# A change to a kernel

A Trainium2 kernel in raw Bass. Each change is traced through the code before it is run; then its result is given, and at the end why.

## The inputs

From the reference program:

~~~python
D_MODEL = 1024
BATCH = 1
SEQ = 1024
DEPTH = 1
CHUNK = 64
D_MIX = 2 * D_MODEL
SSD_WIDTH = D_MIX // 2
SSD_HEAD_DIM = 64
SSD_HEADS = SSD_WIDTH // SSD_HEAD_DIM
SSD_GROUPS = 2
SSD_STATE = 128
SSD_CONV = 4
SSD_XBC = SSD_WIDTH + 2 * SSD_GROUPS * SSD_STATE
ML_WIDTH = D_MIX - SSD_WIDTH
ML_HEADS = 8
ML_HEAD_DIM = ML_WIDTH // ML_HEADS
ML_CONV = 4
IN_COLS = (SSD_WIDTH + SSD_XBC + SSD_HEADS) + (4 * ML_WIDTH + 2 * ML_HEADS)
MOE_GROUPS = 4
EXPERTS_PER_GROUP = 8
N_EXPERTS = MOE_GROUPS * EXPERTS_PER_GROUP
TOP_K = 2
D_EXPERT = D_MODEL // 2
EPS = 1e-6
STAB_INIT = -1e30
HY_WIDTH = 512
HY_GROUPS = 8
HY_ORDER = 2
HY_EMB = 33
HY_BANDS = (HY_EMB - 1) // 2
HY_FILT_HIDDEN = 64
HY_FAST_DECAY = 0.3
HY_SLOW_DECAY = 1.5
HY_DECAY_TARGET = 1e-2
HY_MAX_DECAY = math.log(HY_DECAY_TARGET) / HY_FAST_DECAY
HY_MIN_DECAY = math.log(HY_DECAY_TARGET) / HY_SLOW_DECAY
HY_COLS = 3 * HY_WIDTH
RW_WIDTH = 512
RW_HEAD = 64
RW_HEADS = RW_WIDTH // RW_HEAD
RW_LORA_W = 64
def setup_inputs(seed=0):
    out = dict(first_inputs(seed))
    for name, value in second_inputs(seed + 1).items():
        if name != "x":
            out[name + "_2"] = value
    return out
def setup_inputs(seed=0):
    import zlib
    import numpy as np
    out = dict(_drawn_inputs(seed))
    spreads = {}
    factors = {'ssd_norm_w': 2.738,
     'ml_conv_b': 3.201,
     'ml_i_bias': 64.0,
     'ml_norm_w': 3.235,
     'router_g_b': 13.501,
     'router_e_b': 4.642,
     'rw_w2_2': 5.351,
     'rw_a0_2': 8.0,
     'rw_k_k_2': 25.177,
     'rw_k_a_2': 4.755,
     'rw_gn_w_2': 8.0,
     'rw_gn_b_2': 30.002,
     'ln1_b_2': 2.794,
     'ln2_b_2': 2.881,
     'norm2_w': 2.953,
     'hy_conv_b_2': 3.834,
     'hy_sin_freq_2': 3.174}
    for name, (base, spread) in spreads.items():
        noise = np.random.default_rng([zlib.crc32(name.encode()), seed]).standard_normal(out[name].shape)
        drawn = base * np.exp(spread * noise) if base else spread * noise
        out[name] = __import__('jax').numpy.asarray(drawn.astype(out[name].dtype))
    for name, factor in factors.items():
        out[name] = (out[name] * factor).astype(out[name].dtype)
    return out
~~~

## The kernel

This version passes the check below. Parts that the changes do not touch are left out, as marked.

~~~python
from contextlib import ExitStack
import numpy as np
import concourse.bass as bass
from concourse import mybir
F32 = mybir.dt.float32
U32 = mybir.dt.uint32
I32 = mybir.dt.int32
HALF = mybir.dt.float32r
ACT = mybir.ActivationFunctionType
ALU = mybir.AluOpType
AXX = mybir.AxisListType.X
P = 128
SEQ = 1024
D = 1024
NT = SEQ // P
BIG = 1e30
EPS = 1e-6
CHUNK = 128
# ... lines 19 to 38 left out
HY_W = 512
# ... lines 40 to 49 left out
NF = 2 * SEQ
START = 1
def past(n):
    return n + START
# ... lines 54 to 71 left out
class Stage:
# ... lines 73 to 79 left out
    def sb(self, name, shape, dt=F32):
        return self.stack.enter_context(self.nc.sbuf_tensor(f"{self.name}_{name}", shape, dt))
    def ps(self, name, shape, dt=F32):
        return self.stack.enter_context(self.nc.psum_tensor(f"{self.name}_{name}", shape, dt))
    def sem(self, name, soft=False):
        return Stage.semaphores.take(soft)
# ... lines 86 to 95 left out
def bc(ap, shape):
    return ap.to_broadcast(shape)
def products3(pe, out, l, r, k, kt):
    pe.matmul(out, l[1], r[0], start=(k == 0), stop=False)
    pe.matmul(out, l[0], r[1], start=False, stop=False)
    return pe.matmul(out, l[0], r[0], start=False, stop=(k == kt - 1))
# ... lines 102 to 104 left out
        p_t, ps, oT = s.ps("p_t", [n, 2, 512]), s.ps("ps", [P, NT, 64]), s.sb("oT", [n, SEQ])
        w_hi, w_lo = (s.sb(q, [P, kt, n], HALF) for q in ("w_hi", "w_lo"))
        split, multiplied, copied, done = (s.sem(q) for q in ("split", "multiplied", "copied", "done"))
# ... lines 108 to 130 left out
def gemm(nc, name, a_half, kt, segs, clear=None):
# ... lines 132 to 142 left out
    with Stage(nc, name) as s:
# ... lines 144 to 147 left out
        ps = s.ps("ps", [P, 8, NB])
# ... lines 149 to 155 left out
        stored = [s.sem(f"stored{b}") for b in range(2)]
        high, low, products, by_act, by_dve, cleared, summed, sigmoid, gated, shaped = (s.sem(n) for n in (
# ... lines 158 to 196 left out
            def split(j, q):
                if j < n_all:
                    act.wait_ge(w_in[q], past(16 * (j + 1)))
                    if j >= 2:
                        act.wait_ge(products, past(8 * (j - 1)))
                    act.activation(quarter(w_hi[:, j % 2], q), quarter(w_sb, q), ACT.Copy).then_inc(high, 1)
# ... lines 203 to 257 left out
            def split(j, q):
                if j < n_all:
                    v.wait_ge(high, past(NQ * j + q + 1))
                    v.tensor_tensor(quarter(w_lo[:, j % 2], q), quarter(w_sb, q), quarter(w_hi[:, j % 2], q),
                                    ALU.subtract).then_inc(low, 1)
# ... lines 263 to 337 left out
def project7(nc, name, x7, segs):
# ... lines 339 to 343 left out
    with Stage(nc, name) as s:
# ... lines 345 to 349 left out
        ps = s.ps("ps", [P, 2, 4, 512])
        w_in, par_in = ([s.sem(f"{n}{b}") for b in range(2)] for n in ("w_in", "par_in"))
        high, low, summed, product, p1_ok, u2_ok, u3_ok, c22, c11, c21, c12, begun, shaped, sigmoid, stored = (
            s.sem(n) for n in ("high", "low", "summed", "product", "p1_ok", "u2_ok", "u3_ok", "c22", "c11", "c21", "c12",
                               "begun", "shaped", "sigmoid", "stored"))
# ... lines 355 to 397 left out
            def split(n, i):
                if n < NG:
                    u = 7 * n + i
                    if i == 0:
                        act.wait_ge(w_in[n % 2], past(16 * (n // 2 + 1)))
                    if i == 1:
                        act.wait_ge(summed, past(n + 1))
                    if u >= RING:
                        act.wait_ge(product, past(u - RING + 1))
                    act.activation(ring(u)[0], raw_unit(n, i), ACT.Copy).then_inc(high, 1)
# ... lines 408 to 451 left out
            def split(n, i):
                if n < NG:
                    u = 7 * n + i
                    v.wait_ge(high, past(u + 1))
                    v.tensor_tensor(ring(u)[1], raw_unit(n, i), ring(u)[0], ALU.subtract).then_inc(low, 1)
# ... lines 457 to 514 left out
def gates(nc, small, dt_bias, a_log, i_bias, f_bias, ident, tab, row_tab, ends):
    H, M = SSD_H, ML_H
    with Stage(nc, "gates") as s:
# ... lines 518 to 521 left out
        one, keep = s.sb("one", [M, SEQ]), s.sb("keep", [H, SEQ])
# ... lines 523 to 525 left out
        b_in, pre, exped, w_ok, logd, a_exp, sp_ok, turned, a_sums, m_sums, a_rows, m_rows, back, out = (s.sem(k) for k in (
# ... lines 527 to 649 left out
def mixers(nc, conv, z, vo, row_tab, ends, tab, d_skip, ident, tri, ones, neg_mask, mixT):
    H, G, M, DH = SSD_H, SSD_G, ML_H, ML_D
    W, NX, HH = SSD_W, SSD_W // P, ML_H // 2
    with Stage(nc, "mix") as s:
# ... lines 654 to 664 left out
        p_b, p_c, p_d, p_e, p_f, p_g = (s.ps(n, [P, 512]) for n in ("p_b", "p_c", "p_d", "p_e", "p_f", "p_g"))
# ... lines 666 to 683 left out
        def _(sp):
            sp.dma_start(dsk[:, :], d_skip.partition_broadcast(P)).then_inc(c_in, 16)
            sp.dma_start(el[:, :, :], ends.partition_broadcast(P)).then_inc(c_in, 16)
            for j in range(NCH):
                b, at = j % 2, slice(j * CHUNK, j * CHUNK + CHUNK)
# ... lines 689 to 809 left out
        def _(act):
# ... lines 811 to 848 left out
            def take(j):
                at = slice(j * CHUNK, j * CHUNK + CHUNK)
# ... lines 851 to 882 left out
        def _(v):
# ... lines 884 to 914 left out
            def take(j):
                at = slice(j * CHUNK, j * CHUNK + CHUNK)
# ... lines 917 to 1011 left out
def transpose_in(nc, name, src, dst_t, ident, col0=0):
# ... lines 1013 to 1015 left out
        xt, ps = s.sb("xt", [P, NT, per * P]), s.ps("ps", [P, 8, 512])
        x_in, turned, by_act, by_dve = (s.sem(n) for n in ("x_in", "turned", "by_act", "by_dve"))
# ... lines 1018 to 1053 left out
def residual_norm(nc, name, x, w, ident, hT=None, alpha=1.0, add=None, bias=None, eps=EPS, sum_out=None,
                  y_out=None, also=()):
    layer = bias is not None
    with Stage(nc, name) as s:
# ... lines 1058 to 1060 left out
        ps = s.ps("ps", [P, 4, D // P, P])
        x_in = [s.sem(f"x_in{t}") for t in range(NT)]
        w_in, added, sums, mean_ok, squares, var_ok, root_ok, scaled, weighted, normed, turned, taken, by_act, out = (
# ... lines 1064 to 1095 left out
        def _(act):
# ... lines 1097 to 1112 left out
            def high(t):
# ... lines 1114 to 1119 left out
        def _(v):
# ... lines 1121 to 1145 left out
            def low(t):
                v.wait_ge(by_act, past(t + 1))
                v.tensor_tensor(hT[1][:, :, t * P:t * P + P], ps[:, t % 4], hT[0][:, :, t * P:t * P + P],
                                ALU.subtract).then_inc(taken, 1)
# ... lines 1150 to 1164 left out
        def _(pe):
            if hT is not None:
                for t in range(NT):
                    pe.wait_ge(normed, past(t + 1))
                    if t >= 4:
                        pe.wait_ge(taken, past(t - 3))
# ... lines 1171 to 1304 left out
def experts(nc, xs, ys, w_gate, w_up, w_down, tile_exp, ident):
    KD, KF = D // P, D_EXP // P
    with Stage(nc, "moe") as s:
# ... lines 1308 to 1316 left out
        x_in, stored = ([s.sem(f"{n}{b}") for b in range(2)] for n in ("x_in", "stored"))
        g_in, u_in, d_in = ([s.sem(f"{n}_in{q}") for q in range(2)] for n in "gud")
        turned, xt_hi, xt_lo, g_hi, g_lo, u_hi, u_lo, d_hi, d_lo, a_turned, at_hi, at_lo = (s.sem(n) for n in (
            "turned", "xt_hi", "xt_lo", "g_hi", "g_lo", "u_hi", "u_lo", "d_hi", "d_lo", "a_turned", "at_hi", "at_lo"))
        gated, upped, downed, sig, act_ok, y_act, y_dve = (s.sem(n) for n in (
# ... lines 1322 to 1376 left out
        def _(pe):
# ... lines 1378 to 1385 left out
            def step(j, b, k2, n_used):
# ... lines 1387 to 1394 left out
                mm.then_inc(gated, 1)
# ... lines 1396 to 1420 left out
        def _(act):
            for b in range(2):
                act.nop().then_inc(stored[b], 16)
            def high(sem_in, sem_hi, w, hi, n):
                m = w.shape[1] // 2
                for q in range(2):
                    act.wait_ge(sem_in[q], past(n))
                    act.activation(hi[:, q * m:q * m + m], w[:, q * m:q * m + m], ACT.Copy).then_inc(sem_hi, 1)
# ... lines 1429 to 1432 left out
            def step(j, b, k, n_used):
                first = isinstance(j, int) and j == 0
                act.wait_ge(gated, past(j + 1))
# ... lines 1436 to 1460 left out
        def _(v):
            v.wait_ge(xt_hi, past(1))
            v.tensor_tensor(xT_lo[:, :, :], p_x[:, :, :], xT_hi[:, :, :], ALU.subtract).then_inc(xt_lo, 1)
            def low(sem_hi, sem_lo, w, hi, lo, n):
# ... lines 1465 to 1489 left out
def combine_norm(nc, ys, gate2, slots, x, w, ident, hT, x14, x2, y_out, hy_w, hy_b, mu, par):
    nh, nr, n_par, ND = HY_COLS // P, RW_COLS // P, par.shape[0] // P, D // P
    with Stage(nc, "nf") as s:
        KH, NA = ND // 2, 4
        a, raw = s.sb("a", [P, NA, 2, D]), s.sb("raw", [P, 2, 2, ND, P])
# ... lines 1495 to 1497 left out
        ps = s.ps("ps", [P, 4, ND, P])
        got = [s.sem(f"got{t}", soft=True) for t in range(NT)]
        x_in = [s.sem(f"x_in{t}") for t in range(NT)]
        w_in, par_in, made, par_out, added, squares, var_ok, root_ok, normed, turned, by_act, kept, taken, mixed, high_ok, low_ok, out = (
            s.sem(n) for n in (
            "w_in", "par_in", "made", "par_out", "added", "squares", "var_ok", "root_ok", "normed", "turned", "by_act", "kept",
                               "taken", "mixed", "high_ok", "low_ok", "out"))
        block = s.block()
        def place(t, k):
            at = t % 2 * 512 + t // 2 * P
            return k, slice(at, at + P)
        def sides(n, half):
            o, b = slice(n * P, n * P + P), raw[:, n % 2]
# ... lines 1511 to 1523 left out
        def _(sp):
# ... lines 1525 to 1532 left out
            sp.wait_ge(made, past(1))
# ... lines 1534 to 1540 left out
        def _(pe):
            for t in range(NT):
                pe.wait_ge(normed, past(t + 1))
                if t >= 4:
                    pe.wait_ge(taken, past(t - 3))
# ... lines 1546 to 1549 left out
        def _(act):
# ... lines 1551 to 1556 left out
            def high(t):
                k, o = place(t, slice(KH if t % 2 else 0, ND))
# ... lines 1559 to 1562 left out
                act.activation(raw[:, t // 2 % 2, t % 2], ps[:, t % 4], ACT.Copy).then_inc(kept, 1)
# ... lines 1564 to 1567 left out
            for t in range(NT + 4):
                if t < NT:
                    square(t)
                if 2 <= t < NT + 2:
                    high(t - 2)
# ... lines 1573 to 1575 left out
        def _(v):
# ... lines 1577 to 1587 left out
            def low(t):
                k, o = place(t, slice(KH if t % 2 else 0, ND))
                v.wait_ge(kept, past(t + 1))
                v.wait_ge(by_act, past(t + 1))
                v.tensor_tensor(hT[1][:, k, o], ps[:, t % 4, k], hT[0][:, k, o], ALU.subtract).then_inc(taken, 1)
            def mix(n):
                b = raw[:, n % 2]
# ... lines 1595 to 1598 left out
            def low_sums(n):
                for i, ((src, to), (_, high)) in enumerate(zip(sides(n, 1), sides(n, 0))):
                    v.wait_ge(high_ok, past(3 * n + i + 1))
                    v.tensor_tensor(to, src, high, ALU.subtract).then_inc(low_ok, 1)
# ... lines 1603 to 1605 left out
            for k in range(3):
                v.tensor_copy(taps[:, 0:nh, k:k + 1], hw[:, k].unsqueeze(2))
            v.tensor_copy(taps[:, 0:nh, 3:4], hb[:, :].unsqueeze(2))
            for k in (0, 2):
                v.tensor_scalar(taps[:, nh:nh + nr, k:k + 1], m[:, :].unsqueeze(2), 0.5, None, ALU.mult)
            v.tensor_scalar(taps[:, nh:nh + nr, 1:2], m[:, :].unsqueeze(2), -1.0, 1.0, ALU.mult, ALU.add)
            v.drain()
            v.nop().then_inc(made, 1)
# ... lines 1614 to 1631 left out
HY_ORDER = (4, 0, 2, 6, 5, 3, 7, 1)
# ... lines 1633 to 1637 left out
def hy_mat(j, n):
    return n if j == 0 else 4 + 3 * (j - 1) + n
def hy_inv(j):
    return HY_INV.get(j, HY_INV[4])
def spread_time(v, w, z, before, made):
    def stt(out, a, c, b, op=ALU.add):
        return v.scalar_tensor_tensor(out, a, c, b, ALU.mult, op)
    def tt(out, a, b, op=ALU.add):
        return v.tensor_tensor(out, a, b, op)
    sub = ALU.subtract
    tt(w[:, 16:20], z[:, 0:4], z[:, 4:8], sub)
    tt(w[:, 20:24], z[:, 0:4], z[:, 4:8])
    v.drain()
    before(4)
    tt(w[:, 8:10], w[:, 17:21:3], w[:, 19:23:3], sub).then_inc(made, 1)
    before(5)
    tt(w[:, 10], w[:, 21], w[:, 23], sub)
    tt(w[:, 11], w[:, 17], w[:, 19])
    before(3)
    stt(w[:, 6:8], w[:, 18:23:4], -C4, z[:, 0:5:4])
    before(7)
    tt(w[:, 14:16], w[:, 20:22], w[:, 22:24])
    before(1)
    stt(w[:, 2:4], w[:, 18:23:4], C4, z[:, 0:5:4])
    v.drain()
    tt(w[:, 0], w[:, 14], w[:, 15])
    tt(w[:, 1], w[:, 14], w[:, 15], sub).then_inc(made, 1)
    stt(w[:, 4:6], w[:, 10:12], C4, w[:, 16:19:2]).then_inc(made, 1)
    stt(w[:, 12:14], w[:, 10:12], -C4, w[:, 16:19:2]).then_inc(made, 1)
    stt(w[:, 20:23:2], w[:, 17:24:6], T8, w[:, 19:22:2], sub)
    v.drain()
    stt(w[:, 10:12], w[:, 20:23:2], -C8, w[:, 6:8]).then_inc(made, 1)
    stt(w[:, 16:19:2], w[:, 19:22:2], T8, w[:, 17:24:6])
    v.drain()
    stt(w[:, 6:8], w[:, 20:23:2], C8, w[:, 6:8]).then_inc(made, 1)
    stt(w[:, 14:16], w[:, 16:19:2], -C8, w[:, 2:4]).then_inc(made, 1)
    v.drain()
    stt(w[:, 2:4], w[:, 16:19:2], C8, w[:, 2:4]).then_inc(made, 1)
# ... lines 1676 to 1710 left out
    tt(w[:, 11], w[:, 5], w[:, 4], sub)
    v.drain()
    tt(y(0, 4), w[:, 16:18], w[:, 3:7:3]).then_inc(done, 2)
    tt(y(2), w[:, 18], w[:, 19]).then_inc(done, 1)
    tt(y(6), w[:, 18], w[:, 19], sub).then_inc(done, 1)
    stt(w[:, 4:6], w[:, 14:16], C4, w[:, 1:10:8])
    stt(w[:, 20:22], w[:, 14:16], -C4, w[:, 1:10:8])
    tt(w[:, 12], w[:, 23], w[:, 22])
    tt(w[:, 13], w[:, 23], w[:, 22], sub)
    v.drain()
    stt(y(1, 7), w[:, 10:12], C8, w[:, 4:6]).then_inc(done, 2)
    stt(y(5), w[:, 12], -C8, w[:, 20]).then_inc(done, 1)
    stt(y(3), w[:, 13], -C8, w[:, 21]).then_inc(done, 1)
def hyena_spectrum(nc, net, window, w4, skip, table, spec, top):
    NH = 64
# ... lines 1726 to 1743 stand in the diff
            return 17 * (n // 2) + 9 * (n % 2) + idx + (1 if n % 2 == 0 and idx > 1 else 0) + extra
        def results(n, idx):
            return (0, 1) if n % 2 == 0 and HY_ORDER[idx] == 0 else (0,)
        @block.sync
        def _(sp):
            sp.dma_start(h[:, :], net).then_inc(got, 16)
# ... lines 1750 to 1756 stand in the diff
                    for extra in results(n, idx):
                        i = result(n, idx, extra)
                        sp.wait_ge(taken, past(i + 1))
                        sp.dma_start(top[n // 2] if extra else spec[n // 2, j, n % 2], o[:, i % 2]).then_inc(stored[i % 2], 16)
            for b in range(2):
# ... lines 1762 to 1865 stand in the diff
        def place(kind, i):
            return (4 + 2 * i if i < 4 else 8 + i) if kind else (i if i < 4 else 2 * i - 3)
        def bank(kind, i):
            return ps[place(kind, i) % 4]
# ... lines 1870 to 1877 stand in the diff
                        if c:
# ... lines 1879 to 1889 stand in the diff
            for n, t in enumerate(y_order):
                sp.wait_ge(result, past(n + 1))
                sp.dma_start(rows(out)[:, :, t * P:t * P + P], sT[:, :, t * P:t * P + P]).then_inc(stored, 16)
            sp.wait_ge(stored, past(16 * NT))
        @block.tensor
        def _(pe):
            for n, (src, got) in enumerate(((v_raw, v_in), (x_raw, x_in))):
                pe.wait_ge(got, past(16))
                for t in range(NT):
                    if n:
                        pe.wait_ge(z_dve if t % 2 else z_act, past(t // 2 + 1))
# ... lines 1901 to 1912 stand in the diff
                    pe.wait_ge(evac, past(8 * c - 3 + i))
# ... lines 1914 to 1925 stand in the diff
                    pe.wait_ge(evac, past(8 * c + {2: 1, 3: 2, 4: 3, 6: 4}[i]))
# ... lines 1927 to 1940 stand in the diff
                for i in range(4, 8):
                    back_again(c, i)
            for n, t in enumerate(y_order):
                pe.wait_ge(y_ok, past(8 + n + 1))
                for q in range(4):
                    mm = pe.transpose(ps[n // 2][:, n % 2, q * P:q * P + P], w[:, y_plane[t], q * P:q * P + P], ident)
                mm.then_inc(back, 1)
        @block.scalar
        def _(act):
            for n, (dst, ok) in enumerate(((z, z_act), (x, x_act))):
# ... lines 1951 to 1990 stand in the diff
                def before(j):
                    if c == 0 and j == HY_ORDER[0]:
                        v.wait_ge(turned, past(16))
# ... lines 1994 to 2032 stand in the diff
                    v.wait_ge(x_act, past(4))
                    v.drain()
                    for h in range(2):
                        g = v.tensor_tensor(z[:, 4 * h:4 * h + 4], z[:, 4 * h:4 * h + 4], x[:, 4 * h:4 * h + 4], ALU.mult)
                    g.then_inc(gated, 1)
                    v.drain()
                else:
                    gather_time(v, w, arrived, lambda a, b=None: w[:, y_plane[a]] if b is None else
                                w[:, y_plane[a]:y_plane[b] + 1:y_plane[b] - y_plane[a]], y_ok)
            v.wait_ge(g_in, past(16))
            for n, t in enumerate(y_order):
                v.wait_ge(back, past(n + 1))
                v.tensor_tensor(sT[:, :, t * P:t * P + P], ps[n // 2][:, n % 2].rearrange("p (q t) -> p q t", q=4),
                                gate_t[:, :, t * P:t * P + P], ALU.mult).then_inc(result, 1)
E05 = float(np.exp(-0.5))
RC = 64
NRC = SEQ // RC
RP = RW_W // P
def rw_prepare(nc, conv, w2, a2, g2, cols, ident, bd, sel, sel_t, vecs, vT, kT, gT, el):
    W, R0 = RW_W, HY_COLS
    with Stage(nc, "rp") as s:
# ... lines 2054 to 2062 left out
        ends, rest = s.sb("ends", [P, NRC, 1]), s.sb("rest", [P, RP])
# ... lines 2064 to 2067 left out
        stored = [[s.sem(f"stored{b}{d}") for d in range(2)] for b in range(2)]
        (nl, sq_ok, stat, root, inv, low_w, low_a, low_g, spread, sums, sg_ok, a_ok, g_ok, pad, c_ok, y_ok, m_ok, e1_ok, e2_ok,
         e3_ok, kk_ok, q_ok, kd_ok, t2_ok, vec_ok, bonus_ok, el_ok) = (s.sem(n) for n in (
             "nl", "sq_ok", "stat", "root", "inv", "low_w", "low_a", "low_g", "spread", "sums", "sg_ok", "a_ok", "g_ok",
             "pad", "c_ok", "y_ok", "m_ok", "e1_ok", "e2_ok", "e3_ok", "kk_ok", "q_ok", "kd_ok", "t2_ok", "vec_ok",
# ... lines 2073 to 2083 left out
        def _(sp):
# ... lines 2085 to 2101 left out
            for p in range(RP):
                for d in range(2):
                    n = 2 * p + d
                    ev, od = slice(p * P, p * P + 64), slice(p * P + 64, p * P + P)
# ... lines 2106 to 2116 left out
        def _(pe):
# ... lines 2118 to 2126 left out
            for p in range(RP):
                o = slice(p * P, p * P + P)
# ... lines 2129 to 2162 left out
        def _(act):
# ... lines 2164 to 2175 left out
            for p in range(RP):
# ... lines 2177 to 2192 left out
                for d in range(2):
                    act.activation(m[:, d], a[:, d], ACT.Identity, scale=col(1, p), bias=rest[:, p:p + 1]).then_inc(m_ok, 1)
# ... lines 2195 to 2202 left out
                act.wait_ge(y_ok, past(p + 1))
# ... lines 2204 to 2214 left out
        def _(v):
# ... lines 2216 to 2220 left out
            v.tensor_scalar(rest[:, :], cols_t[:, 1], -1.0, 1.0, ALU.mult, ALU.add).then_inc(pad, 1)
            v.drain()
            for p in range(RP):
# ... lines 2224 to 2238 left out
                v.tensor_tensor(c[:, 1], c[:, 1], bc(ends[:, :, :], [P, NRC, RC + 1]), ALU.subtract).then_inc(y_ok, 1)
# ... lines 2240 to 2266 left out
def rw_scan(nc, vecs, vT, el, sc_mask, p_mask, ident, yT):
    NL, ND = 6, 2 * RP
    half = [slice(0, 64), slice(64, P)]
    with Stage(nc, "rs") as s:
# ... lines 2271 to 2279 left out
        (turned, v_turned, p0_done, scored, mv_done, level, z_done, u_done, s_done, y_done, bk_ok, v_ok, u_ok, mv_ok, lv_q,
         lv_p0, lv_p1, p0_ok, sc_ok, x1_ok, lv_dve, zs_ok, s_ok, y_ok) = (s.sem(n) for n in (
             "turned", "v_turned", "p0_done", "scored", "mv_done", "level", "z_done", "u_done", "s_done", "y_done", "bk_ok",
             "v_ok", "u_ok", "mv_ok", "lv_q", "lv_p0", "lv_p1", "p0_ok", "sc_ok", "x1_ok", "lv_dve", "zs_ok", "s_ok", "y_ok"))
# ... lines 2284 to 2309 left out
        def _(pe):
# ... lines 2311 to 2377 left out
            def ask(j):
# ... lines 2379 to 2384 left out
                if j:
                    pe.wait_ge(y_ok, past(2 * j))
# ... lines 2387 to 2472 left out
        def _(v):
# ... lines 2474 to 2508 left out
            def updated(j):
# ... lines 2510 to 2517 left out
                for d in range(2):
                    k, t = slice(d * RP, d * RP + RP), RC * chunk(d, j)
                    if j < NRC // 2:
                        v.tensor_copy(yT[:, :, t:t + RC], p_y[:, k]).then_inc(y_ok, 1)
                    else:
                        v.tensor_tensor(yT[:, :, t:t + RC], yT[:, :, t:t + RC], p_y[:, k], ALU.add).then_inc(y_ok, 1)
# ... lines 2524 to 2543 left out
        c_in, means, centred, squares, stat, var_ok, root, inv, spread, scaled, biased, done, stored = (s.sem(n) for n in (
            "c_in", "means", "centred", "squares", "stat", "var_ok", "root", "inv", "spread", "scaled", "biased", "done", "stored"))
# ... lines 2546 to 2623 left out
def mixed_outputs(nc, sources, weights, gates_t, m_half):
    KT, NJ = RW_W // P, D // P
    with Stage(nc, "yo") as s:
# ... lines 2627 to 2630 left out
        ps = s.ps("ps", [P, 2, 2, SEQ])
        z_in, w_in, gate_in = ([s.sem(f"{n}{b}") for b in range(2)] for n in ("z_in", "w_in", "gate_in"))
        z_high, z_low, w_high, w_low, first, second, gated, mixed, m_high, m_low = (s.sem(n) for n in (
# ... lines 2634 to 2675 left out
            def split(j):
                if j < NJ:
                    act.wait_ge(w_in[j % 2], past(32 * (j // 2 + 1)))
                    if j >= 2:
                        act.wait_ge(second, past(j - 1))
                    act.activation(w_hi[:, j % 2], w_raw[:, j % 2], ACT.Copy).then_inc(w_high, 1)
# ... lines 2682 to 2692 left out
        def _(v):
            def split(j):
                if j < NJ:
                    v.wait_ge(w_high, past(j + 1))
                    v.tensor_tensor(w_lo[:, j % 2], w_raw[:, j % 2], w_hi[:, j % 2], ALU.subtract).then_inc(w_low, 1)
            def rest(j):
                v.wait_ge(m_high, past(j + 1))
                v.tensor_tensor(m_half[1][:, j], m[:, j % 2], m_half[0][:, j], ALU.subtract).then_inc(m_low, 1)
# ... lines 2701 to 2719 left out
def product_norm(nc, name, half, w_half, raw, w_src, x, w, bias, alpha, ident, y_out):
    KT = D // P
    with Stage(nc, name) as s:
# ... lines 2723 to 2727 left out
        ps, pt = s.ps("ps", [P, 2, D]), s.ps("pt", [P, 2, D // P, P])
        w_in, x_in, out = ([s.sem(f"{n}{b}") for b in range(2)] for n in ("w_in", "x_in", "out"))
        c_in, high, low, done, added, sums, mean_ok, squares, var_ok, root_ok, normed, turned, by_act, by_dve, kept, mixed, mixed_high, mixed_low = (
# ... lines 2731 to 2859 left out
def ffn_up(nc, x7, w_gate, w_up, raw, spare, hid):
    KH, NG = D // P // 2, 2 * (FFN_H // 256)
    RING = 10
    with Stage(nc, "fu") as s:
# ... lines 2864 to 2869 left out
        ps = s.ps("ps", [P, 2, 4, 512])
        w_in, stored = ([s.sem(f"{n}{b}") for b in range(2)] for n in ("w_in", "stored"))
        high, low, summed, product, p1_ok, u2_ok, u3_ok, c22, c11, c21, c12, silu, gated = (s.sem(n) for n in (
# ... lines 2873 to 2901 left out
        def _(pe):
            for n in range(NG):
                for i in range(7):
# ... lines 2905 to 2914 left out
                    hi, lo = ring(u)
# ... lines 2916 to 2924 left out
            def split(n, i):
                if n < NG:
                    u = 7 * n + i
                    if i == 0:
                        act.wait_ge(w_in[n % 2], past(16 * (n // 2 + 1)))
                    if i == 1:
                        act.wait_ge(summed, past(n + 1))
                    if u >= RING:
                        act.wait_ge(product, past(u - RING + 1))
                    act.activation(ring(u)[0], raw_unit(n, i), ACT.Copy).then_inc(high, 1)
# ... lines 2935 to 2958 left out
            def split(n, i):
                if n < NG:
                    u = 7 * n + i
                    v.wait_ge(high, past(u + 1))
                    v.tensor_tensor(ring(u)[1], raw_unit(n, i), ring(u)[0], ALU.subtract).then_inc(low, 1)
# ... lines 2964 to 3023 left out
def gemm_deep(nc, name, aT, w_src, out, n_out=4, factor=None):
    KT = aT.shape[1]
    with Stage(nc, name) as s:
# ... lines 3027 to 3029 left out
        ps = s.ps("ps", [P, NT, 512])
# ... lines 3031 to 3033 left out
        stored = [s.sem(f"stored{b}") for b in range(n_out)]
        used, done, by_act, by_dve, w_high, w_low, high, low = (s.sem(n) for n in (
# ... lines 3036 to 3085 left out
            def split(n):
                if n < 2 * NL:
                    act.wait_ge(w_in[n % 2], past(16 * (n // 2 + 1)))
                    act.activation(w_hi[:, n % 2], w[:, n % 2], ACT.Copy).then_inc(w_high, 1)
# ... lines 3090 to 3107 left out
            def split(n):
                if n < 2 * NL:
                    v.wait_ge(w_high, past(n + 1))
                    v.tensor_tensor(w_lo[:, n % 2], w[:, n % 2], w_hi[:, n % 2], ALU.subtract).then_inc(w_low, 1)
# ... lines 3112 to 3125 left out
class FilterNet:
# ... lines 3127 to 3132 left out
    HALF = (slice(0, 64), slice(64, 128))
# ... lines 3134 to 3138 left out
        self.ft, self.wa, self.wb, self.wc = (s.sb(n, shape) for n, shape in (
            ("net_ft", [self.EMB, SEQ]), ("net_wa", [self.EMB, NH]), ("net_wb", [P, NH]), ("net_wc", [P, NH])))
        self.bb, self.sf = s.sb("net_bb", [P, 3]), s.sb("net_sf", [P, 3])
        self.h, self.k, self.m = (s.sb(f"net_{n}", [P, 512]) for n in "hkm")
        self.ps = s.ps("net_ps", [P, 512])
# ... lines 3144 to 3192 left out
def deep_norm(nc, name, aT, w_src, x, w, out, passes, alpha=1.0, bias=None, eps=EPS, factor=None, sum_out=None, room=None,
# ... lines 3194 to 3198 left out
    with Stage(nc, name) as s:
# ... lines 3200 to 3224 left out
        stored = [s.sem("stored")] if n_r == NT else [s.sem(f"stored{b}") for b in range(n_r)]
        n_out = len(stored)
        summed = [s.sem(f"summed{b}") for b in range(n_r)] if sum_out is not None else None
        c_in = s.sem("c_in")
        w_high, w_low, a_high, a_low, used, done, added, sums, mean_ok, squares, var_ok, root_ok, normed = (
# ... lines 3230 to 3355 left out
        def _(act):
            def split(n):
                p, k = unit(n)
                o, m = side(n)
                free(act, n)
                act.wait_ge(w_in[n % NR], past(16 * (n // NR + 1)))
                act.activation(w_hi[:, n % NB], w_raw[:, n % NR], ACT.Copy).then_inc(w_high, 1)
                if stream:
                    act.wait_ge(a_in[n % NR], past(16 * (n // NR + 1)))
                f = {} if factor is None else dict(scale=fac[:, k:k + 1])
                act.activation(a_hi[:, n % NB, 0:m], left(n), ACT.Copy, **f).then_inc(a_high, 1)
# ... lines 3367 to 3385 left out
            def high(t):
# ... lines 3387 to 3422 left out
            def split(n):
                p, k = unit(n)
                o, m = side(n)
                v.wait_ge(w_high, past(n + 1))
                v.tensor_tensor(w_lo[:, n % NB], w_raw[:, n % NR], w_hi[:, n % NB], ALU.subtract).then_inc(w_low, 1)
                v.wait_ge(a_high, past(n + 1))
                if factor is None:
                    v.tensor_tensor(a_lo[:, n % NB, 0:m], left(n), a_hi[:, n % NB, 0:m], ALU.subtract).then_inc(a_low, 1)
                else:
                    v.scalar_tensor_tensor(a_lo[:, n % NB, 0:m], left(n), fac[:, k:k + 1], a_hi[:, n % NB, 0:m],
                                           ALU.mult, ALU.subtract).then_inc(a_low, 1)
# ... lines 3434 to 3500 left out
def constants():
# ... lines 3502 to 3509 left out
    at = np.arange(P) % 64
# ... lines 3511 to 3523 left out
    ahead, back, weight = [], [], 2.0 / NF
    for j in range(8):
        if j == 0:
# ... lines 3527 to 3531 left out
            extra = [s0, c0n]
# ... lines 3533 to 3544 left out
    lo, hi = np.log(1e-2) / 1.5, np.log(1e-2) / 0.3
# ... lines 3546 to 3558 left out
def halves(nc, own, name):
    return [own.enter_context(nc.sbuf_tensor(f"{name}_{half}", [P, D // P, SEQ], HALF)) for half in ("hi", "lo")]
# ... lines 3561 to 3606 left out
            x14, xm2 = ([own2.enter_context(nc.sbuf_tensor(f"x2T_{name}_{half}", [P, n, 512], HALF)) for half in ("hi", "lo")]
                        for name, n in (("sum14", D // P), ("sum2", D // P // 2)))
# ... lines 3609 to 3618 left out
def second_layer(nc, A, C, scratch, x2, conv2, gates2, net, out):
    spec, top = scratch("spec", [2, NT, 2, P, HY_W]), scratch("top", [2, P, HY_W])
# ... lines 3621 to 3636 left out
    with ExitStack() as own:
# ... lines 3638 to 3640 left out
        with ExitStack() as own2:
            raw = own2.enter_context(nc.sbuf_tensor("x3T_raw", [P, D // P, SEQ], F32))
# ... lines 3643 to 3651 left out
    made = {}
# ... lines 3653 to 3658 left out
        C = {n: ctx.enter_context(nc.sbuf_tensor(f"k_{n}", [P, P], F32))[:, :] for n in names}
# ... lines 3660 to 3701 left out
~~~

## The check

Each version is built for the chip and then run in the instruction-level simulator with its race detector on. The run must end, and the outputs must be finite and agree with the reference within bounds. A version can fail by a data race, a semaphore race, a deadlock, NaN or inf, wrong values, a read of memory that it has not written, or a refusal by the build. The simulator fills memory that was never written with NaN and refuses most reads of bytes that still belong to an earlier tile. The race detector takes semaphore waits and drains, with what follows from them, as order. Queue order serves between TensorE's matmuls and transposes, except in the row-tile case below; on another engine it does not order a compute instruction's write after an earlier compute instruction's read, whatever the distance. It also counts as data races, when nothing orders them, two engines on one PSUM bank and 32-partition quadrant, reads included; two matmuls from different row tiles of one tiling mode into one bank and quadrant; and two Pool instructions in which different Q7 cores both read or both write the same 16 partitions, the cores being counted from each operand's start partition. A wait on an engine's compute instruction covers its earlier compute instructions. Most reads of SBUF or PSUM bytes last written under another tensor's name are refused, padding included.

## Change 1, to the kernel above

~~~diff
--- before.py
+++ after.py
@@ -1726,18 +1726,16 @@
     half = [slice(0, NH), slice(NH, P)]
     NM = HY_MATS_F
     with Stage(nc, "hf") as s:
-        w, f, win = s.sb("w", [P, 24, HY_W]), s.sb("f", [P, NT, HY_W]), s.sb("win", [P, NT, HY_W])
-        hi, lo = (s.sb(n, [P, 16, HY_W], HALF) for n in ("hi", "lo"))
-        tb_hi, tb_lo = (s.sb(n, [P, NM, P], HALF) for n in ("tb_hi", "tb_lo"))
+        w, f, win = s.sb("w", [P, 2, 24, HY_W]), s.sb("f", [P, NT, HY_W]), s.sb("win", [P, NT, HY_W])
+        tb = s.sb("tb", [P, NM, P])
         wp, o, sk = s.sb("wp", [P, 2, 2, HY_W]), s.sb("o", [P, 2, HY_W]), s.sb("sk", [1, 2, HY_W])
         h = s.sb("h", [P, 512])
-        p_f, p_o = [s.ps(f"p_f{b}", [P, 2, HY_W]) for b in range(2)], [s.ps(f"p_o{b}", [P, HY_W]) for b in range(4)]
+        p_f, p_o = [s.ps(f"p_f{b}", [P, 2, HY_W]) for b in range(3)], [s.ps(f"p_o{b}", [P, HY_W]) for b in range(2)]
         got, got4, win_in, table_in = (s.sem(n) for n in ("got", "got4", "win_in", "table_in"))
         stored = [s.sem(f"stored{b}") for b in range(2)]
-        summed, filt, windowed, made, high, low, multiplied, taken, tab_high, tab_low = (s.sem(n) for n in (
-            "summed", "filt", "windowed", "made", "high", "low", "multiplied", "taken", "tab_high", "tab_low"))
+        summed, filt, windowed, made, multiplied, taken = (s.sem(n) for n in (
+            "summed", "filt", "windowed", "made", "multiplied", "taken"))
         block = s.block()
-        raw = w[:, 0:7].rearrange("p a b -> p (a b)")[:, 0:NM * P].rearrange("p (a b) -> p a b", b=P)
         w4_raw = f[:, 0:4].rearrange("p (o d) n -> p o d n", d=2)
         N_OUT = 2 * (2 * NT + 1)
         def result(n, idx, extra=0):
@@ -1750,7 +1748,7 @@
             for r in half:
                 sp.dma_start(w4_raw[r], w4.rearrange("p (o d n) -> p o d n", o=2, d=2)).then_inc(got4, 16)
             sp.dma_start(sk[:, :, :], skip.rearrange("(a o) n -> a o n", a=1)).then_inc(got4, 16)
-            sp.dma_start(raw, table).then_inc(table_in, 16)
+            sp.dma_start(tb[:, :, :], table).then_inc(table_in, 16)
             sp.dma_start(win[:, :, :], window).then_inc(win_in, 16)
             for n in range(4):
                 for idx, j in enumerate(HY_ORDER):
@@ -1762,104 +1760,86 @@
                 sp.wait_ge(stored[b], past(16 * (N_OUT // 2)))
         @block.tensor
         def _(pe):
-            def filters(n):
-                for c in range(4):
-                    if 4 * n + c >= 2:
-                        pe.wait_ge(windowed, past(4 * n + c - 1))
+            def filters(n, chunks):
+                for c in chunks:
+                    i = 4 * n + c
+                    if i >= 3:
+                        pe.wait_ge(windowed, past(i - 2))
                     for q in range(2):
                         t = HY_KEEP[2 * c + q]
                         r, at = half[t // 4], (t % 4) * P
-                        mm = pe.matmul(p_f[c % 2][:, q], h[r, at:at + P], wp[r, n // 2, n % 2], start=True, stop=True)
+                        mm = pe.matmul(p_f[i % 3][:, q], h[r, at:at + P], wp[r, n // 2, n % 2], start=True, stop=True)
                     mm.then_inc(filt, 1)
             def transform(n):
                 for idx, j in enumerate(HY_ORDER):
-                    pe.wait_ge(low, past(8 * n + idx + 1))
+                    pe.wait_ge(made, past(8 * n + idx + 1))
                     for extra in results(n, idx):
                         i = result(n, idx, extra)
-                        if i >= 4:
-                            pe.wait_ge(taken, past(i - 3))
+                        if i >= 2:
+                            pe.wait_ge(taken, past(i - 1))
                         mats = [hy_mat(j, q) for q in HY_FWD[j][2 * (n % 2):2 * (n % 2) + 2]]
                         if extra:
                             mats = (HY_MATS + 1, 1)
                         elif j == 0 and n % 2:
                             mats = (HY_MATS, 3)
                         for q in range(2):
-                            mm = products3(pe, p_o[i % 4][:, :], [t[:, mats[q]] for t in (tb_hi, tb_lo)],
-                                           [t[:, 2 * j + q] for t in (hi, lo)], q, 2)
+                            mm = pe.matmul(p_o[i % 2][:, :], tb[:, mats[q]], w[:, n % 2, 2 * j + q], start=(q == 0), stop=(q == 1))
                         mm.then_inc(multiplied, 1)
             pe.wait_ge(got, past(16))
             pe.wait_ge(summed, past(1))
-            filters(0)
-            pe.wait_ge(tab_low, past(1))
+            filters(0, range(4))
+            pe.wait_ge(table_in, past(16))
             for n in range(4):
                 if n + 1 < 4:
-                    filters(n + 1)
+                    filters(n + 1, range(3))
                 transform(n)
+                if n + 1 < 4:
+                    filters(n + 1, (3,))
         @block.scalar
         def _(act):
-            def keep(i):
+            for i in range(N_OUT):
                 act.wait_ge(multiplied, past(i + 1))
                 if i >= 2:
                     act.wait_ge(stored[i % 2], past(16 * (i // 2)))
-                act.activation(o[:, i % 2], p_o[i % 4][:, :], ACT.Copy).then_inc(taken, 1)
-            act.wait_ge(table_in, past(16))
-            act.activation(tb_hi[:, :, :], raw, ACT.Copy).then_inc(tab_high, 1)
-            for n in range(5):
-                for idx, j in enumerate(HY_ORDER):
-                    if n:
-                        for extra in results(n - 1, idx):
-                            keep(result(n - 1, idx, extra))
-                    if n < 4:
-                        act.wait_ge(made, past(8 * n + idx + 1))
-                        act.activation(hi[:, 2 * j:2 * j + 2], w[:, 2 * j:2 * j + 2], ACT.Copy).then_inc(high, 1)
+                act.activation(o[:, i % 2], p_o[i % 2][:, :], ACT.Copy).then_inc(taken, 1)
         @block.vector
         def _(v):
             v.wait_ge(got4, past(48))
             v.tensor_tensor(wp[:, :, 0], w4_raw[:, :, 0], w4_raw[:, :, 1], ALU.add)
             v.tensor_tensor(wp[:, :, 1], w4_raw[:, :, 0], w4_raw[:, :, 1], ALU.subtract).then_inc(summed, 1)
-            v.wait_ge(tab_high, past(1))
-            v.tensor_tensor(tb_lo[:, :, :], raw, tb_hi[:, :, :], ALU.subtract).then_inc(tab_low, 1)
             v.wait_ge(win_in, past(16))
             v.wait_ge(summed, past(1))
             for n in range(4):
                 for c in range(4):
                     v.wait_ge(filt, past(4 * n + c + 1))
-                    v.tensor_tensor(f[:, 2 * c:2 * c + 2], p_f[c % 2][:, :, :], win[:, 2 * c:2 * c + 2], ALU.mult
+                    v.tensor_tensor(f[:, 2 * c:2 * c + 2], p_f[(4 * n + c) % 3][:, :, :], win[:, 2 * c:2 * c + 2], ALU.mult
                                     ).then_inc(windowed, 1)
                 v.drain()
                 if n % 2 == 0:
                     v.tensor_tensor(f[0:1, 0], f[0:1, 0], sk[:, n // 2], ALU.add)
                     v.drain()
                 def before(j):
-                    if n == 0:
-                        v.wait_ge(tab_low, past(1))
-                if n:
-                    v.wait_ge(low, past(8 * n))
-                spread_time(v, w, f, before, made)
-                for idx, j in enumerate(HY_ORDER):
-                    o2 = slice(2 * j, 2 * j + 2)
-                    v.wait_ge(high, past(8 * n + idx + 1))
-                    v.tensor_tensor(lo[:, o2], w[:, o2], hi[:, o2], ALU.subtract).then_inc(low, 1)
+                    if n >= 2 and j == HY_ORDER[0]:
+                        v.wait_ge(multiplied, past(result(n - 2, 7) + 1))
+                spread_time(v, w[:, n % 2], f, before, made)
+                v.drain()
 def hyena(nc, conv, spec, top, f_table, i_table, ident, sT, out):
-    C = 2
+    C, NS = 2, 4
     NM = HY_MATS
     with Stage(nc, "hc") as s:
         w, x = s.sb("w", [P, 24, HY_W]), s.sb("x", [P, NT, HY_W])
-        hi, lo = (s.sb(n, [P, 16, HY_W], HALF) for n in ("hi", "lo"))
-        ft_hi, ft_lo, it_hi, it_lo = (s.sb(n, [P, NM, P], HALF) for n in ("ft_hi", "ft_lo", "it_hi", "it_lo"))
-        sp_, tp = s.sb("sp", [P, 2, 2, HY_W]), s.sb("tp", [P, HY_W])
+        ft, it = (s.sb(n, [P, NM, P]) for n in ("ft", "it"))
+        y = s.sb("y", [P, 8, 2, HY_W])
+        sp_, tp = s.sb("sp", [P, NS, 2, HY_W]), s.sb("tp", [P, HY_W])
         ps = [s.ps(f"ps{b}", [P, 2, HY_W]) for b in range(4)]
         f_in, i_in, v_in, x_in, g_in = (s.sem(n) for n in ("f_in", "i_in", "v_in", "x_in", "g_in"))
-        s_in, top_in = [s.sem(f"s_in{b}") for b in range(2)], s.sem("top_in")
-        (turned, z_act, z_dve, x_act, x_dve, ft_high, ft_low, it_high, it_low, made, a_high, a_low, forward, prod,
-         y_high, y_low, inverse, evac, y_ok, gated, back, result, stored) = (s.sem(n) for n in (
-             "turned", "z_act", "z_dve", "x_act", "x_dve", "ft_high", "ft_low", "it_high", "it_low", "made", "a_high", "a_low",
-             "forward", "prod", "y_high", "y_low", "inverse", "evac", "y_ok", "gated", "back", "result", "stored"))
+        s_in, top_in = [s.sem(f"s_in{b}") for b in range(NS)], s.sem("top_in")
+        turned, z_act, z_dve, x_act, x_dve, made, forward, prod, inverse, evac, y_ok, gated, back, result, stored = (
+            s.sem(n) for n in ("turned", "z_act", "z_dve", "x_act", "x_dve", "made", "forward", "prod", "inverse", "evac",
+                               "y_ok", "gated", "back", "result", "stored"))
         block = s.block()
         z = sT[:, :, :].rearrange("p a b -> p (a b)").rearrange("p (k n) -> p k n", n=HY_W)
         gate_t = x[:, :, :].rearrange("p a b -> p (a b)").rearrange("p (q t) -> p q t", q=4)
-        raw = w[:, 16:23].rearrange("p a b -> p (a b)")[:, 0:NM * P].rearrange("p (a b) -> p a b", b=P)
-        i_raw = w[:, 0:7].rearrange("p a b -> p (a b)")[:, 0:NM * P].rearrange("p (a b) -> p a b", b=P)
         v_raw, x_raw = (w[:, 8 * b:8 * b + 8].rearrange("p a b -> p (a b)").rearrange("p (q t) -> p q t", q=4) for b in range(2))
         y_plane = {0: 0, 4: 2, 2: 7, 6: 8, 1: 14, 7: 15, 5: 22, 3: 23}
         y_order = (0, 4, 2, 6, 1, 7, 5, 3)
@@ -1870,8 +1850,8 @@
         @block.sync
         def _(sp):
             sp.dma_start(v_raw, rows(conv[0:HY_W, :])).then_inc(v_in, 16)
-            sp.dma_start(raw, f_table).then_inc(f_in, 16)
             sp.dma_start(x_raw, rows(conv[HY_W:2 * HY_W, :])).then_inc(x_in, 16)
+            sp.dma_start(ft[:, :, :], f_table).then_inc(f_in, 16)
             for c in range(C):
                 for i, j in enumerate(HY_ORDER):
                     if i == 1:
@@ -1879,11 +1859,10 @@
                             sp.wait_ge(prod, past(2))
                         sp.dma_start(tp[:, :], top[c]).then_inc(top_in, 16)
                     if c == 0 and i == 2:
-                        sp.wait_ge(a_low, past(8))
-                        sp.dma_start(i_raw, i_table).then_inc(i_in, 16)
-                    if 8 * c + i >= 2:
-                        sp.wait_ge(prod, past(8 * c + i - 1))
-                    sp.dma_start(sp_[:, i % 2], spec[c, j].rearrange("s p n -> p s n")).then_inc(s_in[i % 2], 16)
+                        sp.dma_start(it[:, :, :], i_table).then_inc(i_in, 16)
+                    if 8 * c + i >= NS:
+                        sp.wait_ge(prod, past(8 * c + i - NS + 1))
+                    sp.dma_start(sp_[:, i % NS], spec[c, j].rearrange("s p n -> p s n")).then_inc(s_in[i % NS], 16)
                 if c == 0:
                     sp.wait_ge(gated, past(1))
                     sp.dma_start(gate_t, rows(conv[2 * HY_W:3 * HY_W, :])).then_inc(g_in, 16)
@@ -1901,12 +1880,12 @@
                     for q in range(4):
                         mm = pe.transpose(ps[t // 2][:, t % 2, q * P:q * P + P], src[:, q, t * P:t * P + P], ident)
                     mm.then_inc(turned, 1)
-            pe.wait_ge(ft_low, past(1))
+            pe.wait_ge(f_in, past(16))
             pe.wait_ge(x_act, past(4))
             pe.wait_ge(x_dve, past(4))
             def ahead(c, i):
                 j = HY_ORDER[i]
-                pe.wait_ge(a_low, past(8 * c + i + 1))
+                pe.wait_ge(made, past(8 * c + i + 1))
                 if i >= 4:
                     pe.wait_ge(prod, past(8 * c + (2, 4, 5, 6)[i - 4]))
                 elif c:
@@ -1914,12 +1893,12 @@
                 mats = HY_FWD[j]
                 for part in range(2):
                     for q in range(2):
-                        mm = products3(pe, bank(0, i)[:, part], [t[:, hy_mat(j, mats[2 * part + q])] for t in (ft_hi, ft_lo)],
-                                       [t[:, 2 * j + q] for t in (hi, lo)], q, 2)
+                        mm = pe.matmul(bank(0, i)[:, part], ft[:, hy_mat(j, mats[2 * part + q])], w[:, 2 * j + q],
+                                       start=(q == 0), stop=(q == 1))
                 mm.then_inc(forward, 1)
             def back_again(c, i):
                 j = HY_ORDER[i]
-                pe.wait_ge(y_low, past(8 * c + i + 1))
+                pe.wait_ge(prod, past(8 * c + i + 1))
                 if i in (0, 1, 5, 7):
                     pe.wait_ge(prod, past(8 * c + {0: 1, 1: 3, 5: 7, 7: 8}[i]))
                 else:
@@ -1927,14 +1906,14 @@
                 mats = hy_inv(j)
                 for part in range(2):
                     for q in range(2):
-                        mm = products3(pe, bank(1, i)[:, part], [t[:, hy_mat(j, mats[2 * part + q])] for t in (it_hi, it_lo)],
-                                       [t[:, 2 * j + q] for t in (hi, lo)], q, 2)
+                        mm = pe.matmul(bank(1, i)[:, part], it[:, hy_mat(j, mats[2 * part + q])], y[:, i, q],
+                                       start=(q == 0), stop=(q == 1))
                 mm.then_inc(inverse, 1)
             for c in range(C):
                 for i in range(4):
                     ahead(c, i)
                 if c == 0:
-                    pe.wait_ge(it_low, past(1))
+                    pe.wait_ge(i_in, past(16))
                 for i in range(4):
                     back_again(c, i)
                     ahead(c, i + 4)
@@ -1951,40 +1930,19 @@
                 for t in range(0, NT, 2):
                     act.wait_ge(turned, past(8 * n + t + 1))
                     act.activation(dst[:, HY_KEEP[t]], ps[t // 2][:, 0], ACT.Copy).then_inc(ok, 1)
-                if n == 0:
-                    act.wait_ge(f_in, past(16))
-                    act.activation(ft_hi[:, :, :], raw, ACT.Copy).then_inc(ft_high, 1)
-            def split(c, i):
-                j = HY_ORDER[i]
-                act.wait_ge(prod, past(8 * c + i + 1))
-                b = 20 + 2 * (i % 2)
-                act.activation(hi[:, 2 * j:2 * j + 2], w[:, b:b + 2], ACT.Copy).then_inc(y_high, 1)
             def keep(c, i):
                 j = HY_ORDER[i]
                 act.wait_ge(inverse, past(8 * c + i + 1))
                 act.activation(w[:, 2 * j:2 * j + 2], bank(1, i)[:, :, :], ACT.Copy).then_inc(evac, 1)
             for c in range(C):
-                for i, j in enumerate(HY_ORDER):
-                    act.wait_ge(made, past(8 * c + i + 1))
-                    act.activation(hi[:, 2 * j:2 * j + 2], w[:, 2 * j:2 * j + 2], ACT.Copy).then_inc(a_high, 1)
-                for i in range(10):
-                    if i < 8:
-                        split(c, i)
-                    if c == 0 and i == 0:
-                        act.wait_ge(i_in, past(16))
-                        act.activation(it_hi[:, :, :], i_raw, ACT.Copy).then_inc(it_high, 1)
-                    if i >= 2:
-                        if c == 0 and i == 2:
-                            act.wait_ge(it_low, past(1))
-                        keep(c, i - 2)
+                for i in range(8):
+                    keep(c, i)
         @block.vector
         def _(v):
             for n, (dst, ok) in enumerate(((z, z_dve), (x, x_dve))):
                 for t in range(1, NT, 2):
                     v.wait_ge(turned, past(8 * n + t + 1))
                     v.tensor_copy(dst[:, HY_KEEP[t]], ps[t // 2][:, 1]).then_inc(ok, 1)
-            v.wait_ge(ft_high, past(1))
-            v.tensor_tensor(ft_lo[:, :, :], raw, ft_hi[:, :, :], ALU.subtract).then_inc(ft_low, 1)
             v.wait_ge(z_act, past(4))
             v.drain()
             for c in range(C):
@@ -1994,39 +1952,25 @@
                 def arrived(n):
                     v.wait_ge(evac, past(8 * c + n))
                 spread_time(v, w, z, before, made)
-                for i in range(8):
-                    o = slice(2 * HY_ORDER[i], 2 * HY_ORDER[i] + 2)
-                    v.wait_ge(a_high, past(8 * c + i + 1))
-                    v.tensor_tensor(lo[:, o], w[:, o], hi[:, o], ALU.subtract).then_inc(a_low, 1)
-                def rest(i):
-                    j, b = HY_ORDER[i], 20 + 2 * (i % 2)
-                    v.wait_ge(y_high, past(8 * c + i + 1))
-                    v.tensor_tensor(lo[:, 2 * j:2 * j + 2], w[:, b:b + 2], hi[:, 2 * j:2 * j + 2], ALU.subtract).then_inc(y_low, 1)
                 v.wait_ge(top_in, past(16 * c + 16))
                 for i, j in enumerate(HY_ORDER):
                     v.wait_ge(forward, past(8 * c + i + 1))
-                    v.wait_ge(s_in[i % 2], past(16 * (4 * c + i // 2 + 1)))
-                    src, b = bank(0, i), 20 + 2 * (i % 2)
-                    hx, hy = (bc(sp_[:, i % 2, part].unsqueeze(1), [P, 2, HY_W]) for part in range(2))
-                    q = z[:, 0:4] if i % 2 else w[:, 16:20]
+                    v.wait_ge(s_in[i % NS], past(16 * ((8 * c + i) // NS + 1)))
+                    src = bank(0, i)
+                    hx, hy = (bc(sp_[:, i % NS, part].unsqueeze(1), [P, 2, HY_W]) for part in range(2))
+                    q = z[:, 0:4] if i % 2 else w[:, 20:24]
                     if j == 0:
-                        v.tensor_tensor(q[:, 0], src[:, 0], sp_[:, i % 2, 0], ALU.mult)
+                        v.tensor_tensor(q[:, 0], src[:, 0], sp_[:, i % NS, 0], ALU.mult)
                         v.tensor_tensor(q[:, 1], src[:, 1], tp[:, :], ALU.mult)
                     else:
                         v.tensor_tensor(q[:, 0:2], src[:, :, :], hx, ALU.mult)
                     v.tensor_tensor(q[:, 2:4], src[:, :, :], hy, ALU.mult)
                     v.drain()
-                    if i >= 2:
-                        v.wait_ge(y_low, past(8 * c + i - 1))
-                    v.tensor_tensor(w[:, b], q[:, 0], q[:, 3], ALU.subtract)
-                    v.tensor_tensor(w[:, b + 1], q[:, 2], q[:, 1], ALU.add).then_inc(prod, 1)
-                    if i:
-                        rest(i - 1)
-                    if c == 0 and i == 1:
-                        v.wait_ge(it_high, past(1))
-                        v.tensor_tensor(it_lo[:, :, :], i_raw, it_hi[:, :, :], ALU.subtract).then_inc(it_low, 1)
-                rest(7)
-                v.wait_ge(y_low, past(8 * c + 8))
+                    if c:
+                        v.wait_ge(inverse, past(8 * (c - 1) + i + 1))
+                    v.tensor_tensor(y[:, i, 0], q[:, 0], q[:, 3], ALU.subtract)
+                    v.tensor_tensor(y[:, i, 1], q[:, 2], q[:, 1], ALU.add).then_inc(prod, 1)
+                v.drain()
                 if c == 0:
                     gather_time(v, w, arrived, lambda a, b=None: z[:, HY_KEEP[a]] if b is None else
                                 z[:, HY_KEEP[a]:HY_KEEP[b] + 1:HY_KEEP[b] - HY_KEEP[a]], y_ok)
~~~

### Trace

1. The hunks in order.
 - `hyena_spectrum` storage: `w` gets two halves of 24 planes. `hi`, `lo`, `tb_hi` and `tb_lo` go, and one F32 `tb` arrives. `p_f` becomes three two-bank tiles and `p_o` two one-bank tiles.
 - Its SP: the table goes straight into `tb`.
 - Its PE: filters use `i % 3`, transforms use `i % 2` with single fp32 matmuls, and `filters(n + 1)` is cut into chunks 0 to 2 and chunk 3.
 - Its ACT: only evacuations remain. Its DVE: splits go, `before` waits on `multiplied`, and an end drain is added.
 - `hyena` storage: `ft`, `it`, `y` and four `sp_` slots. Splits go, PE reads `w` and `y`, and `q` uses `w[:, 20:24]`.

2. Space. The spectrum stage gains 48 KiB for `w` and loses 64 KiB of `hi`/`lo` plus one table copy. `hyena` loses 64 KiB and two table copies, and gains 32 KiB for `y` and 8 KiB for `sp_`. Both shrink. Spectrum PSUM is 3·2 + 2·1 = 8 banks, as 2·2 + 4·1 was. Each `[P, HY_W]` output is 512 fp32, exactly one bank. The new matmuls have F32 on both sides, SBUF in and PSUM out, the same operand kind as the kept `h` by `wp` matmul.

3. Are the filter banks reused safely? Chunk i writes `p_f[i % 3]` after `windowed, past(i - 2)`, which is chunk i-3 done. Chunk 3 waits for 1, chunk 7 for 5, chunk 15 for 13. DVE reads `p_f[(4 * n + c) % 3]`, the same index. The two `q` matmuls may use different row halves, but they lie in different banks, and a bank's next writer waits through DVE. No row-tile conflict opens.

4. Does the reordered PE program stall? `filters(0)` needs windowed 1. Chunks 4, 5, 6 need 2, 3, 4, all produced by DVE at n=0 before its spread. `transform(0)` needs made 1 to 8, from that spread. Chunk 7 then needs windowed 5, made from filt 5, already issued. DVE's wait for filt 8 sits in n=1, and `transform(0)` does not depend on it. The middle trip repeats: chunks 8, 9, 10 need 6, 7, 8; `transform(1)` needs made 16; chunk 11 needs 9. At n=3 only `transform(3)` is left. There is no cycle.

5. `p_o`: result i waits for `taken, past(i - 1)`, meaning result i-2 copied. ACT copies i=0..33 in order, with `stored[i % 2]` at 16·(i//2), so `o` is free. SP waits `past(i + 1)` before each store. The last i=33 waits for 16·16 on `stored[1]`, after the store of 31, and that store needs only taken 32.

6. Can DVE overwrite a `w` half that PE still reads? `spread_time` first writes planes 16 to 23, and PE reads only `2 * j + q`, 0 to 15. The first write to a low plane, `w[:, 8:10]`, follows `before(4)`, and 4 is `HY_ORDER[0]`. For n=2 it waits for `result(0, 7) + 1` = 9; `transform(0)` yields results 0 to 8, nine. For n=3, result(1,7)=16, so 17, which is the total after `transform(1)`. Both halves are covered.

7. Do the `made` counts mean final planes? Increments come after planes 8:10, 0:2, 4:6, 12:14, 10:12, 6:8, 14:16, 2:4, which is j = 4, 0, 2, 6, 5, 3, 7, 1. None is rewritten after its count. PE's wait for 8n+idx+1 therefore fits direct reads. DVE's own rewrites of `f` and of scratch planes at the next n come after `v.drain()`. The first overwrite of `w4_raw` inside `f` follows the wait on `summed`.

8. `tb` is filled under its own name by one DMA, and PE waits `table_in, past(16)`. The Trainium skill's DMA page says that only the full 16 means all data landed; this wait asks for it. `ft` and `it` have the same form with `f_in` and `i_in`, and each lies in fresh space, so dropping the wait on `a_low` before the `it` load exposes nothing.

9. The `sp_` ring. Load g=8c+i waits for prod g-3, so load 4 waits for 1 and load 8 for 5. `s_in[i % 4]` is awaited at 16·(g//4+1): g=0 gives 16, g=4 gives 32, g=15 gives 64. Load g+4 is issued only after prod g+1, which follows DVE's wait on load g, so two loads never share a semaphore in flight. `prod` is posted after the drain behind both `sp_` readers.

10. Does `q = w[:, 20:24]` race with the spread's tail? The last instruction after the last drain reads planes 16, 18, 2, 3. Planes 20 and 22 were last read before that drain. So 20:24 is free at i=0, where 16:20 would not have been. `z[:, 0:4]` at i=1 is likewise long drained. At i=2 the earlier readers of 20:24 lie before the drain of i=1. The drain after the loop covers readers at i=6 and 7 before `gather_time`.

11. `y[:, i]`: PE waits `prod, past(8 * c + i + 1)`, posted on the second half and covering the first. At c=1, DVE waits for inverse i+1 before overwriting, hence PE's c=0 reads are over.

12. PE now reads `w` directly while ACT's `keep` writes back into the same planes. `keep(c, i)` waits for inverse 8c+i+1. PE issues `ahead(c, i)` before `back_again(c, i)` for every i (0 to 3 first, then back 0, ahead 4, and on), so that wait covers the read. DVE has left `spread_time` by prod 8c+1, which inverse 8c+1 needs. DVE's `gather_time` interior is partly left out, but its `arrived` waits follow evacuations, and `keep` is the earlier writer of those planes. The c=1 spread follows the c=0 gather, which needs the evacuations and so the forward reads.

13. The `hyena` banks. Back 0 takes place 4, bank 0, after prod 1. Back 1 takes place 6, bank 2, after prod 3. Ahead 4 takes place 5, bank 1, after prod 2. Ahead 7 takes place 11, bank 3, after prod 6. Back 5 takes place 13 after prod 7 (ahead 6). Back 7 takes place 15 after prod 8. Each names the previous reader. Removing ACT's splits leaves `keep` in inverse order, as evac counts assume.

14. Weighing: no fault found. Arithmetic moves from three split products to fp32 ones, which loses nothing. The riskiest new access is PE reading the `w` half that DVE refills; `v.wait_ge(multiplied, past(result(n - 2, 7) + 1))` closes it, and `keep`'s wait on `inverse` does so in `hyena`. The forecast is a pass, with residual doubt in the unprinted gather lines.

Verdict before the run: it passes the check (chance of passing: 87 in 100).

### Result

The version passed the check. It also gave the right result on a Trainium2 chip.

## Why change 1 passed

A near version failed with a data race:

~~~text
RaceCondition: Single-core race (core 0)
WRITE(hc_w) without proper synchronization with prior op READ(hc_w) which is DVE instruction #1964, but this WRITE is only synchronized with DVE instructions through #1963.
Prior Instruction I-16240 : DVE TensorScalarPtr out=[dt.float32@hc_w_set+1024:[[12288, 128], [1, 1024]]] in=[dt.float32@hc_w_set+8192:[[12288, 128], [1024, 2], [1, 512]], 0.9238795325112867, dt.float32@hc_w_set+1024:[[12288, 128], [1, 1024]]] op0=AluOpType.mult reverse0=False op1=AluOpType.add reverse1=False apply_transpose=False is_tensor_scalar_addr=False is_scalar_tensor_tensor=True is_tensor_tensor_scan=False negate_second_output=False  update:S[set13_32]++1
[cut]
~~~

From that version to this one:

~~~diff
--- before.py
+++ after.py
@@ -1959,5 +1959,5 @@
                     src = bank(0, i)
                     hx, hy = (bc(sp_[:, i % NS, part].unsqueeze(1), [P, 2, HY_W]) for part in range(2))
-                    q = z[:, 0:4] if i % 2 else w[:, 16:20]
+                    q = z[:, 0:4] if i % 2 else w[:, 20:24]
                     if j == 0:
                         v.tensor_tensor(q[:, 0], src[:, 0], sp_[:, i % NS, 0], ALU.mult)
~~~

The easiest place to break is the first `q` write after `spread_time` in `hyena`. The last spread instruction, `stt(w[:, 2:4], w[:, 16:19:2], C8, w[:, 2:4]).then_inc(made, 1)`, reads planes 16 and 18, and no drain follows it.

The near version used `w[:, 16:20]` for even i. Its message names that read: offset 8192 is plane 16 at 512 elements a plane, step 1024, count 2, output at plane 2, with DVE synchronised only through #1963. The message cuts off the writer. The likely one is `v.tensor_tensor(q[:, 0:2], src[:, :, :], hx, ALU.mult)` at i=0, which writes planes 16 and 17.

This version writes `w[:, 20:24]`. Planes 20 to 23 were last read before the final `v.drain()` of the spread, so that drain orders the write.

The kernel before the change also used planes 16 to 19. There DVE first waited for `a_high` up to `past(8 * c + 8)`. ACT raised that count only after the eighth `made`, which the last spread instruction posts. The change removed this detour with the splits. `v.wait_ge(forward, past(8 * c + i + 1))` at i=0 needs only the first `made` of the pass.

The deciding rule, from the check's text, is that queue order on DVE does not order a write after an earlier read. The chip run was right for this version; the near version on a chip is not run.

The trace in hindsight. The forecast was right. Step 10 decided it: "20:24 is free at i=0, where 16:20 would not have been" is exactly the near version's fault. Step 14 ranked other accesses as riskiest, but their closures also hold: `result(0, 7) + 1` is 9 and `result(1, 7) + 1` is 17.

Recounted: eight PSUM banks, result 33 waiting for 256 on `stored[1]`, ring waits of 16, 32 and 64, and bank places 4, 6, 5, 11, 13 and 15.

Step 12 rested on left-out lines of `gather_time`. The passing run settles that doubt for the simulator, and the correct chip output shows that run was right.

To carry over. When a change removes a split or copy stage, check which same-engine write-after-read its cross-engine wait used to order, and match the planes of each new first write against the reads made after the last drain.
